# A change to a kernel

A Trainium2 kernel in raw Bass. Each change is traced through the code before it is run; then its result is given, and at the end why.

## The inputs

From the reference program:

~~~python
D_MODEL = 1024
BATCH = 1
SEQ = 1024
DEPTH = 2
CTX_LEN = 256
GRID_W = 64
HEAD_DIM = 64
ROPE_BASE = 10000.0
EPS = 1e-6
NEG_INF = -1e30
ATTN_SCALE = HEAD_DIM ** -0.5
Q_BLOCK = 128
N_EVEN = (DEPTH + 1) // 2
N_ODD = DEPTH // 2
A_HEADS = 8
A_KV_HEADS = 2
A_GROUP = A_HEADS // A_KV_HEADS
WINDOW = 128
A_WIDTH = A_HEADS * HEAD_DIM
B_HEADS = 4
B_VDIM = 2 * HEAD_DIM
B_WIDTH = B_HEADS * B_VDIM
EVEN_SPLITS = (A_WIDTH, A_KV_HEADS * HEAD_DIM, A_KV_HEADS * HEAD_DIM, A_WIDTH,
               B_HEADS * 2 * HEAD_DIM, B_HEADS * 2 * HEAD_DIM, B_WIDTH, B_WIDTH)
EVEN_IN = sum(EVEN_SPLITS)
G_HEADS = 4
G_DK = (D_MODEL // 2) // G_HEADS
G_DV = D_MODEL // G_HEADS
G_RANK = 16
G_TAU = 16.0
G_CHUNK = 64
ODD_SPLITS = (G_HEADS * G_DK, G_HEADS * G_DK, G_HEADS * G_DV, G_HEADS * G_DV, G_RANK, G_RANK)
ODD_IN = sum(ODD_SPLITS)
DEPTH_2 = 1
CHUNK = 64
N_META = 16
POOL_GROUPS = 4
POOL_WINDOWS = (2, 4, 8, 16)
POOL_WIDTH = D_MODEL // 4
CONV_WIDTH = D_MODEL // 4
def setup_inputs(seed=0):
    out = dict(first_inputs(seed))
    for name, value in second_inputs(seed + 1).items():
        if name != "x":
            out[name + "_2"] = value
    return out
def setup_inputs(seed=0):
    import zlib
    import numpy as np
    out = dict(_drawn_inputs(seed))
    spreads = {}
    factors = {'a_q_norm': 8.0,
     'a_k_norm': 8.0,
     'a_sink': 8.0,
     'b_q_norm': 4.919,
     'b_k_norm': 5.105,
     'b_lambda_q1': 44.842,
     'b_lambda_k1': 4.551,
     'b_lambda_q2': 3.817,
     'b_lambda_k2': 2.972,
     'b_subln': 3.238,
     'gla_ba_f': 3.615,
     'gla_ba_b': 3.732,
     'norm1_g_2': 3.06,
     'pool_b_2': 23.271,
     'conv_b_2': 17.583,
     'conv_ln_g_2': 17.068,
     'conv_ln_b_2': 29.606,
     'router_g_b_2': 17.62,
     'router_e_b_2': 41.978,
     'final_g_2': 8.013,
     'norm2_g_2': 6.32}
    for name, (base, spread) in spreads.items():
        noise = np.random.default_rng([zlib.crc32(name.encode()), seed]).standard_normal(out[name].shape)
        drawn = base * np.exp(spread * noise) if base else spread * noise
        out[name] = jnp.asarray(drawn.astype(out[name].dtype))
    for name, factor in factors.items():
        out[name] = (out[name] * factor).astype(out[name].dtype)
    return out
~~~

## The kernel

This version passes the check below. Parts that the changes do not touch are left out, as marked.

~~~python
# ... lines 1 to 4 stand in the diff
F32 = mybir.dt.float32
F32R = mybir.dt.float32r
BF16 = mybir.dt.bfloat16
ALU = mybir.AluOpType
ACT = mybir.ActivationFunctionType
AX = mybir.AxisListType.X
P = 128
D = 1024
KD = D // P
T = 1024
CTX = 256
META = 16
L2 = META + T
# ... lines 18 to 25 left out
CONV_K = 31
GC = 64
GH, GDK, GDV = 4, 128, 256
NE, EH = 16, 256
TILES1 = [(0, 512), (512, 512), (1024, 256)]
TILES2 = [(0, 352), (352, 352), (704, 336)]
# ... lines 32 to 34 left out
        self.par, self.con = sb("params", [P, PARAM_N]), sb("consts", [P, CONST_N])
# ... lines 36 to 86 left out
ROUTE_WIDTHS = [("before", P), ("tile_end", 7), ("tile_at", 16), ("spare_off", 16), ("tile_no", 15)]
PARAM_WIDTHS = [
# ... lines 89 to 100 left out
PARAM_AT, PARAM_N = offsets(PARAM_WIDTHS)
def col(tile, at, name, j=None, w=1):
    o, width = at[name]
    if j is None:
        return tile[:, o:o + width]
    return tile[:, o + j:o + j + w]
class Chain:
    def __init__(self, eng, sem):
        self.eng, self.sem, self.n = eng, sem, 0
# ... lines 110 to 113 left out
def phase(nc, ctx):
    mine = []
    def sb(name, shape, dt=F32):
        return ctx.enter_context(nc.sbuf_tensor(f"{name}_{nc_tag(nc)}", shape, dt))
    def ps(name, shape, dt=F32):
        return ctx.enter_context(nc.psum_tensor(f"{name}_{nc_tag(nc)}", shape, dt))
    def sem(name):
        if not name.startswith("gp_"):
            mine.append(ctx.enter_context(nc.semaphore(f"{name}_{nc_tag(nc)}")))
            return mine[-1]
        return nc.alloc_semaphore(f"{name}_{nc_tag(nc)}")
# ... lines 125 to 147 left out
def setup_phase(nc, E, dram):
    with ExitStack() as ctx:
        sb, ps, sem = phase(nc, ctx)
        tiles = sb("adaln_w", [P, KD, 3 * D])
# ... lines 152 to 163 left out
        def _(eng):
            eng.dma_start(E.par[:], dram["params"]).then_inc(loaded, 16)
# ... lines 166 to 177 left out
        def _(eng):
# ... lines 179 to 181 left out
            eng.activation(sg[:], col(E.par, PARAM_AT, "cond"), ACT.Exp, scale=-1.0).then_inc(asteps, 1)
# ... lines 183 to 185 left out
            eng.activation(rows[:, 0:3 * 512], rows_p[:, 0:3, :].rearrange("p b n -> p (b n)"), ACT.Copy).then_inc(rows_ready, 1)
        @block.vector
        def _(eng):
# ... lines 189 to 193 left out
            eng.tensor_tensor(E.sc[:], col(E.par, PARAM_AT, "cond"), sg[:], ALU.mult).then_inc(cond_ready, 1)
# ... lines 195 to 210 left out
        def _(eng):
            eng.wait_ge(cond_ready, 1)
            for i in range(KD):
                eng.wait_ge(w_in[i], 16)
                for g in range(6):
                    mm = eng.matmul(rows_p[:, g, :], E.sc[:, 2 * i:2 * i + 2], tiles[:, i, 512 * g:512 * g + 512],
                                    start=(i == 0), stop=(i == KD - 1))
            mm.then_inc(rows_done, 1)
            eng.wait_ge(rows_ready, 2)
            for f in range(3 * KD):
                mm = eng.transpose(acc[:, 2 * f:2 * f + 2], rows[:, f * P:(f + 1) * P],
                                   col(E.con, CONST_AT, "ident")[0:2, 0:2])
            mm.then_inc(mod_done, 1)
def norm_phase(nc, E, x_of, tiles, gain_of, shift_of, hi, lo, out=None, out_dram=None, wts=None):
    with ExitStack() as ctx:
        sb, ps, sem = phase(nc, ctx)
# ... lines 227 to 233 left out
        if wts:
            wts.sems(sem)
# ... lines 236 to 243 left out
        def _(eng):
# ... lines 245 to 261 left out
            for t, (off, n) in enumerate(tiles):
                for k in range(KD):
                    if out is None:
# ... lines 265 to 267 left out
                        if s is None:
                            eng.activation(hi[:, k, off:off + n], u[:, i % 4, 0:n], ACT.Copy).then_inc(hi_ready, 1)
# ... lines 270 to 328 left out
        self.first, self.last, self.gates, self.hi, self.lo = first, last, gates, hi, lo
        self.slot, self.reuse, self.needs, self.merged = slot, reuse, needs, merged
class Job:
    def __init__(self, w, k0, k1, rhs, tiles, kind, **kw):
        self.w, self.k0, self.k1, self.rhs, self.tiles, self.kind = w, k0, k1, rhs, tiles, kind
        self.a = JobArgs(**kw)
class Weights:
    def __init__(self, nc, ctx, dram, ring=3):
# ... lines 337 to 339 left out
        self.hi, self.lo = (ctx.enter_context(nc.sbuf_tensor(f"w_{n}_{tag}", [P, 2, KD * P], F32R)) for n in ("hi", "lo"))
# ... lines 341 to 345 left out
    def first_hi(self, eng):
        eng.wait_ge(self.loaded, 32)
        eng.activation(self.hi[:], self.stage[:, 0:2, :], ACT.Copy).then_inc(self.rounded, 1)
# ... lines 349 to 355 stand in the diff
        NW = max(j.w for j in jobs) + 1
        last_job = {j.w: i for i, j in enumerate(jobs)}
        kinds = {j.kind for j in jobs}
        NTmax = 1280 if "rope" in kinds or any(j.tiles[-1][0] + j.tiles[-1][1] > L2 for j in jobs) else L2
        wdram, NSTG, stage, whi, wlo = wts.dram, wts.ring, wts.stage, wts.hi, wts.lo
        acc = [ps(f"acc{i}", [P, 3, 512]) for i in range(2)]
        w_in = [sem(f"w_loaded{i}") for i in range(NSTG)]
        w_hi, w_lo, mm = sem("w_hi_ready"), sem("w_lo_ready"), sem("products")
        free = [sem(f"acc_free{i}") for i in range(2)]
        steps = sem("dve_steps")
        if spill is not None:
            spilled = sem("residual_spilled")
        out_stored = [sem(f"out_stored{i}") for i in range(2)]
        tiles_before = [sum(len(j.tiles) for j in jobs[:i]) for i in range(NJ + 1)]
        free_before = {}
# ... lines 371 to 407 left out
        if "up" in kinds:
            s1 = sb("silu_up", [P, L2])
            h2 = sb("hidden", [P, 3, 352])
            cb = sb("comb", [P, 2, L2])
            hhi, hlo = comb["hhi"], comb["hlo"]
# ... lines 413 to 416 left out
        if adaln is not None:
            flat = E.X[:].rearrange("p k n -> p (k n)")
            ring, cond = (flat[:, a:a + 2 * D].rearrange("p (b n) -> p b n", b=2) for a in (0, 2 * D))
# ... lines 420 to 429 stand in the diff
        order = {}
        for kd in ("up", "he", "down", "gate"):
            n = 0
            for i, j in enumerate(jobs):
                if j.kind == kd:
                    for t in range(len(j.tiles)):
                        order[i, t] = n
                        n += 1
        @block.sync
        def _(eng):
            if "rope" in kinds:
                eng.dma_start(tab[:], E.tables).then_inc(tab_in, 16)
            for w in range(2, NW):
# ... lines 443 to 445 left out
                if w == 8 and spill is not None:
                    eng.dma_start(spill, E.X[:, :, 0:META + T]).then_inc(spilled, 16)
            if spill is not None:
                eng.wait_ge(spilled, 16)
        @block.gpsimd
# ... lines 451 to 458 stand in the diff
                for f in range(3 * KD):
                    if f >= 2:
                        eng.wait_ge(ring_used, 2 * (f - 1))
                    eng.dma_start(ring[:, f % 2, :], adaln["w"][f]).then_inc(ring_in[f % 2], 16)
            if "gate" in kinds:
                for i, j in enumerate(jobs):
                    if j.kind == "gate":
                        for t, (off, w) in enumerate(j.tiles):
                            if i >= 1:
                                eng.wait_ge(free[(i - 1) % 2], free_before[i - 1] + t + 1)
                            eng.dma_start(gt[:, t, 0:w], j.a.gates[:, off:off + w]).then_inc(gate_in[t], 16)
            if "up" in kinds:
                for e in range(NE):
                    if e >= 2:
                        eng.wait_ge(he_ready, 6 * (e - 1))
                    eng.dma_start(cb[:, e % 2, :], comb["dram"][e:e + 1, :].to_broadcast([P, L2])).then_inc(cb_in[e % 2], 16)
        @block.scalar
        def _(eng):
            def round_w(w):
                eng.wait_ge(w_in[w % NSTG], 16 * (w // NSTG + (w % NSTG >= 2)))
                eng.activation(whi[:, w % 2, :], stage[:, w % NSTG, :], ACT.Copy).then_inc(w_hi, 1)
            def store(i):
                n, j = turn[i], jobs[i]
                width = j.tiles[-1][0] + j.tiles[-1][1]
                if j.kind == "store":
                    eng.wait_ge(free[i % 2], free_before[i] + len(j.tiles))
# ... lines 485 to 489 left out
            def out_high(i, t, src):
# ... lines 491 to 493 left out
                eng.activation(outb[:, turn[i] % 2, 0, off:off + n].bitcast(F32R), src, ACT.Copy).then_inc(out_hi, 1)
# ... lines 495 to 510 left out
            for i, j in enumerate(jobs):
                if adaln is not None and i == 1:
# ... lines 513 to 519 left out
                if last_job[j.w] == i and j.w + 2 < NW:
                    eng.wait_ge(mm, tiles_before[i + 1])
                    round_w(j.w + 2)
                a = acc[i % 2]
                for t, (off, n) in enumerate(j.tiles):
                    src = a[:, t, 0:n]
                    if j.kind == "store":
                        if t == 0 and turn[i] >= 2:
# ... lines 528 to 533 stand in the diff
                    elif j.kind == "rope":
                        if t == 0 and i != ropes[0]:
                            eng.wait_ge(out_lo, halved_tiles[i])
                        eng.wait_ge(mm, tiles_before[i] + t + 1)
                        eng.activation(sq[:, off:off + n], src, ACT.Square).then_inc(xg_ready, 1)
                        eng.activation(xg[:, off:off + n], src, ACT.Copy, scale=j.a.gain).then_inc(free[i % 2], 1)
                    elif j.kind == "decay":
                        eng.wait_ge(mm, tiles_before[i] + t + 1)
                        eng.activation(fz[:, off:off + n], src[0:FH, :], ACT.Identity,
                                       bias=col(E.par, PARAM_AT, "bforget")[0:FH, :]).then_inc(free[i % 2], 1)
                    elif j.kind == "up":
                        q = order[i, t]
                        if q >= 3:
                            eng.wait_ge(he_ready, q - 2)
                        eng.wait_ge(mm, tiles_before[i] + t + 1)
                        eng.activation(s1[:, off:off + n], src, ACT.Silu).then_inc(free[i % 2], 1)
                    elif j.kind == "he":
                        q = order[i, t]
                        if j.a.reuse is not None:
                            eng.wait_ge(mm, tiles_before[j.a.reuse + 1])
                        eng.wait_ge(he_ready, q + 1)
                        eng.activation(hhi[:, j.a.slot, off:off + n], h2[:, t, 0:n], ACT.Copy).then_inc(he_hi, 1)
                    elif j.kind == "gate" and j.a.last:
                        eng.wait_ge(gated, 6 * j.a.f + 3 + t + 1)
                        eng.activation(halves(j.a.hi[:, j.a.f, off:off + n]), merged(t, n), ACT.Copy).then_inc(m_hi, 1)
                if j.kind == "store":
                    store(i)
                if j.kind == "decay":
                    eng.wait_ge(free[i % 2], len(j.tiles))
# ... lines 563 to 574 left out
        def _(eng):
# ... lines 576 to 580 left out
            def hidden(i, j):
                e = order[i, 0] // 6
                for t, (off, n) in enumerate(j.tiles):
                    eng.wait_ge(mm, tiles_before[i] + t + 1)
                    eng.wait_ge(free[1 - i % 2], free_before[i - 1] + t + 1)
                    if order[i, t] >= 3:
                        eng.wait_ge(he_lo, order[i, t] - 2)
                    eng.tensor_tensor(h2[:, t, 0:n], acc[i % 2][:, t, 0:n], s1[:, off:off + n],
                                      ALU.mult).then_inc(free[i % 2], 1)
                if order[i, 0] % 6 == 0:
                    eng.wait_ge(cb_in[e % 2], 16 * (e // 2 + 1))
                for t, (off, n) in enumerate(j.tiles):
                    eng.wait_ge(free[i % 2], free_before[i] + t + 1)
                    eng.tensor_tensor(h2[:, t, 0:n], h2[:, t, 0:n], cb[:, e % 2, off:off + n], ALU.mult).then_inc(he_ready, 1)
                for t, (off, n) in enumerate(j.tiles):
                    eng.wait_ge(he_hi, order[i, t] + 1)
                    eng.tensor_tensor(hlo[:, j.a.slot, off:off + n], h2[:, t, 0:n],
                                      hhi[:, j.a.slot, off:off + n].bitcast(F32), ALU.subtract).then_inc(he_lo, 1)
            def log_sigmoid():
                eng.wait_ge(f_act, 3)
                chain(eng.memset(fo[:], 1.0))
                chain(eng.scalar_tensor_tensor(fz[:], fz[:], 0.0, fa[:], ALU.min, ALU.subtract))
                chain(eng.tensor_scalar(fz[:], fz[:], 1.0 / SCALE, None, ALU.mult))
            def decay_sums():
                chain(eng.tensor_tensor_scan(fa[:], fo[:], fz[:], 0.0, ALU.mult, ALU.add))
            def decay_split():
# ... lines 607 to 614 stand in the diff
            def silu_rows(step):
                if step == 0:
                    eng.wait_ge(cond_exp, 1)
                    chain(eng.tensor_scalar(ring[:], ring[:], 1.0, None, ALU.add))
                elif step == 1:
# ... lines 620 to 631 left out
            def out_low(i, t, x):
                off, n = jobs[i].tiles[t]
                eng.wait_ge(out_hi, halved_tiles[i] + t + 1)
                hi, lo = (outb[:, turn[i] % 2, h, off:off + n] for h in range(2))
                rope = jobs[i].kind == "rope"
                ins = eng.tensor_tensor(lo.bitcast(F32R), x[:, off:off + n] if rope else x, hi, ALU.subtract)
                ins.then_inc(out_lo, 1)
# ... lines 639 to 644 stand in the diff
            for i, j in enumerate(jobs):
                if last_job[j.w] == i and j.w + 2 < NW:
                    split_w(j.w + 2)
                a = acc[i % 2]
                if j.kind == "he":
                    hidden(i, j)
                    continue
                for t, (off, n) in enumerate(j.tiles):
                    src = a[:, t, 0:n]
                    if j.kind == "resid":
                        eng.wait_ge(mm, tiles_before[i] + t + 1)
                        xs = E.X[:, j.a.f, X0 + off:X0 + off + n]
                        eng.scalar_tensor_tensor(xs, src, j.a.gate_of(t), xs, ALU.mult, ALU.add).then_inc(free[i % 2], 1)
                    elif j.kind in ("add", "down"):
                        eng.wait_ge(mm, tiles_before[i] + t + 1)
                        xs = E.X[:, j.a.f, off:off + n]
                        q = order.get((i, t), 0)
                        eng.tensor_tensor(xs, src, xs, ALU.add).then_inc(free[i % 2], 1)
# ... lines 663 to 682 left out
                    elif j.kind == "gate":
                        q = order[i, t]
                        g = q // 3
                        eng.wait_ge(mm, tiles_before[i] + t + 1)
                        eng.wait_ge(gate_in[t], 16 * (g + 1))
                        m, gate, x = merged(t, n), halves(gt[:, t, 0:n]), halves(src)
                        if j.a.first:
                            if q >= 9:
                                eng.wait_ge(m_lo, q // 9 * 3 - 3 + t + 1)
                            eng.tensor_tensor(m, x, gate, ALU.mult).then_inc(free[i % 2], 1)
                            eng.wait_ge(free[i % 2], free_before[i] + t + 1)
                        else:
# ... lines 695 to 697 left out
                            eng.tensor_tensor(halves(gtmp[:, 0:n]), x, gate, ALU.mult).then_inc(free[i % 2], 1)
                            eng.wait_ge(free[i % 2], free_before[i] + t + 1)
                            eng.tensor_tensor(m, m, halves(gtmp[:, 0:n]), ALU.add).then_inc(gated, 1)
                        if j.a.last:
                            n_hi[0] += 1
                            eng.wait_ge(m_hi, n_hi[0])
                            eng.tensor_tensor(halves(j.a.lo[:, j.a.f, off:off + n]), m,
                                              halves(j.a.hi[:, j.a.f, off:off + n]).bitcast(F32),
# ... lines 706 to 711 stand in the diff
                    modulate(i - 5)
            if adaln is not None:
                for f in range(NJ - 5, 3 * KD):
# ... lines 715 to 718 left out
        def _(eng):
            pending = []
            def rope_aux(i, t):
# ... lines 722 to 724 left out
                eng.wait_ge(free[i % 2], free_before[i] + t + 1)
# ... lines 726 to 732 left out
            for i, j in enumerate(jobs):
# ... lines 734 to 736 left out
                if i >= 2:
                    eng.wait_ge(free[i % 2], free_before[i])
# ... lines 739 to 742 left out
                hi, lo, c0 = j.rhs
                nk = j.k1 - j.k0
                for k in range(nk):
                    kb = (j.k0 + k) * P
                    for lhs, rhs in ((whi, hi), (whi, lo), (wlo, hi)):
                        first, last = k == 0 and lhs is whi and rhs is hi, k == nk - 1 and lhs is wlo
                        for t, (off, n) in enumerate(j.tiles):
                            mmi = eng.matmul(a[:, t, 0:n], lhs[:, j.w % 2, kb:kb + P],
                                             rhs[:, c0 + k, off:off + n], start=first, stop=last)
                            if last:
                                mmi.then_inc(mm, 1)
# ... lines 754 to 761 left out
def split_phase(nc, E, src_dram, n_chunks, width, hi, lo, wts, ring=6, spill=None):
    half = width // 2
    pieces = [(c, off) for c in range(n_chunks) for off in (0, half)]
    with ExitStack() as ctx:
        sb, ps, sem = phase(nc, ctx)
# ... lines 767 to 771 left out
        wts.sems(sem)
        block = ctx.enter_context(nc.Block())
        @block.sync
        def _(eng):
# ... lines 776 to 781 left out
            if spill is not None:
                eng.dma_start(E.X[:, :, 0:META + T], spill).then_inc(restored, 16)
                eng.wait_ge(restored, 16)
        @block.scalar
        def _(eng):
            for i, (c, off) in enumerate(pieces):
                eng.wait_ge(loaded[i % ring], 16 * (i // ring + 1))
                eng.activation(hi[:, c, off:off + half], stage[:, i % ring, :], ACT.Copy).then_inc(rounded, 1)
# ... lines 790 to 797 left out
class Unit:
    def __init__(self, side, q0, blocks, masks=()):
        self.side, self.q0, self.blocks, self.masks = side, q0, blocks, dict(masks)
        self.at, n = [], 0
        for _, w in blocks:
            self.at.append(n)
# ... lines 804 to 806 left out
        for at, (tok, w) in zip(self.at, blocks):
# ... lines 808 to 810 left out
            else:
                self.segs.append((at, tok, w))
class Chunk:
# ... lines 814 to 820 stand in the diff
        WMAX = max(u.width for c in chunks for u in c.units)
        NB = -(-NT // P)
        NC, NK = len(chunks), len(chunks[0].k)
        qs = sb("q_stack", [P, 2, 2, NT], F32R)
        kh, kl = (sb(n, [P, 2, NK, NT], F32R) for n in ("k_hi", "k_lo"))
        if fox:
            q2 = sb("q_rows", [P, 2, 2, NT], F32R)
        vraw, v = sb("v_raw", [P, NT]), sb("v", [P, 2, NB, P])
        if not fox:
            gate = sb("gate", [P, 2, NT])
        oT = sb("o_t", [P, 2, NT])
# ... lines 832 to 841 left out
        NTB = 2 if SBK + SB1 < 6 else 1
        NOB = 8 - SBK - SB1 - NTB
        S = [ps("scores0", [P, SBK * 512]), ps("scores1", [P, SB1 * 512])]
        TB = [ps(f"transposed{i}", [P, 512]) for i in range(NTB)]
# ... lines 846 to 851 left out
        copied = [sem(f"transposed_copied{i}") for i in range(NTB)]
        ss_ready, ms_ready, root_ready = sem("o_square_ready"), sem("o_mean_ready"), sem("o_root_ready")
        gate_in = [sem(f"gate_loaded{i}") for i in range(2)]
# ... lines 855 to 864 stand in the diff
        NU = len(units)
        s_of, s_last = [], []
        for q in range(NU * (2 if diff else 1)):
            wide = units[q // 2 if diff else q][1].width > SB1 * 512
            s_of.append(0 if wide or q == 0 else 1 - s_of[-1])
            same = [p for p in range(q) if s_of[p] == s_of[q]]
            s_last.append(same[-1] if same else None)
# ... lines 872 to 874 left out
        first_unit = [sum(len(ch.units) for ch in chunks[:c]) for c in range(NC + 1)]
        outs_before = [n // per_out for n in first_unit]
        NO = NU // per_out
        QKD = 16 * (6 + 3 * NK if fox else 4 + 4 * NK)
# ... lines 879 to 904 left out
        def _(eng):
            for c, ch in enumerate(chunks):
# ... lines 907 to 922 left out
                if not fox:
# ... lines 924 to 927 left out
                if c == 0:
                    for dst, x in restore:
                        eng.dma_start(dst, x).then_inc(restored, 16)
            if restore:
                eng.wait_ge(restored, 16 * len(restore))
        @block.gpsimd
        def _(eng):
# ... lines 935 to 948 stand in the diff
                for a in range(2):
                    f, one, nf = chunks[c].frow[a]
# ... lines 951 to 953 left out
                    eng.dma_start(kl[66:68, c % 2, a, :], nf).then_inc(rows_in, 16)
                eng.wait_ge(rows_in, 128 * (c + 1))
# ... lines 956 to 973 stand in the diff
        def softmaxes(i):
            return [(2 * i + a, a) for a in range(2)] if diff else [(i, units[i][1].side)]
# ... lines 976 to 1029 left out
        def _(eng):
# ... lines 1031 to 1047 left out
            def weights(i):
                u, r = units[i][1], un[:, i % 4, :]
                eng.wait_ge(exped, per * (i + 1))
                if diff:
# ... lines 1052 to 1057 left out
                    eng.scalar_tensor_tensor(wd[:, i % 2, 0:u.width], pr[:, q1, 0:u.width], r[:, 1:2], pr[:, q0, 0:u.width],
                                             ALU.mult, ALU.add).then_inc(w_ready, 1)
# ... lines 1060 to 1065 left out
            def output(m):
# ... lines 1067 to 1070 left out
                for n in range(per_out):
                    at = HD * units[i + n][1].side
                    dst = on[:, m % 4, at:at + dv]
# ... lines 1074 to 1080 left out
            def normalise(i):
                eng.wait_ge(root_ready, i + 1)
                dst = on[:, i % 4, :]
                eng.tensor_scalar(dst, dst, un[:, i % 4, 3:4], None, ALU.mult).then_inc(on_ready, 1)
            def finish(m):
# ... lines 1086 to 1093 left out
                src = TB[g % NTB][:, 0:P]
                dst = oT[:, c % 2, u.q0:u.q0 + P]
# ... lines 1096 to 1105 left out
            def values(c, g):
# ... lines 1107 to 1112 left out
                rest = NT - 4 * g * P
# ... lines 1114 to 1117 left out
                                          T1[:, 0:full * P].rearrange("p (b f) -> p b f", f=P))
                if full < nb:
# ... lines 1120 to 1146 stand in the diff
                j = i - 1
                if j >= 0:
                    for vg in values_at[j]:
# ... lines 1150 to 1156 left out
                if j < 0:
                    continue
# ... lines 1159 to 1164 left out
                if diff:
                    output(j)
                elif j >= 1 and j % per_out == 0:
# ... lines 1168 to 1175 stand in the diff
                output(NO - 1)
            for m in outputs_after(NU - 1):
                finish(m)
        @block.tensor
        def _(eng):
            def scores(i, n):
# ... lines 1182 to 1184 left out
                if fox and i == first_unit[c]:
                    eng.wait_ge(rows_in, 128 * (c + 1))
                for q, a in softmaxes(i)[n:n + 1]:
                    if s_last[q] is not None:
# ... lines 1189 to 1218 left out
            def weights_t(i, g):
                u = units[i][1]
                src = wd[:, i % 2, :] if diff else pr[:, i % 4, :]
# ... lines 1222 to 1287 left out
def gla_phase(nc, E, dram):
    with ExitStack() as ctx:
        sb, ps, sem = phase(nc, ctx)
        NB, NX, NCB, NCH = NT1 // P, T // P, CTX // P, NT1 // GC
# ... lines 1292 to 1294 left out
        ST = flat[:, 0:2 * NX * GDV].rearrange("p (d b n) -> p d b n", d=2, n=GDV)
        OX = flat[:, 4096:8192].rearrange("p (s e n) -> p s e n", s=2, e=2)
        reset = flat[:, 8192:8192 + NT1]
        RUN = flat[:, 9472:9984].rearrange("p (d n) -> p d n", d=2)
# ... lines 1299 to 1305 left out
        QQ, KD = sb("q_decayed", [P, 2, 2, NX, 3, GC]), sb("k_decayed", [P, 2, 2, T])
# ... lines 1307 to 1434 left out
        def _(eng):
# ... lines 1436 to 1489 left out
            def states(h):
                eng.wait_ge(kq_done, 2 * h + 2)
                for n in range(NS):
                    for d in range(2):
# ... lines 1494 to 1499 left out
                        else:
                            src = RUN[:, d, :] if n < NCB else ST[:, d, n - NCB, :]
# ... lines 1502 to 1663 left out
def branch_phase(nc, E, dram, hi, lo):
    with ExitStack() as ctx:
        sb, ps, sem = phase(nc, ctx)
# ... lines 1667 to 1670 left out
        y = sb("conv_y", [P, 2, L2])
# ... lines 1672 to 1715 left out
        def _(eng):
            eng.wait_ge(pin, 32)
            for j in range(2):
# ... lines 1719 to 1721 left out
                for t, (off, n) in enumerate(TILES2):
                    mm = eng.matmul(acc[:, t, 0:n], pw[:, j, :], diff[:, off:off + n], start=True, stop=True)
# ... lines 1724 to 1726 left out
            for t, (off, n) in enumerate(TILES2):
                for j in range(2):
                    mm = eng.matmul(acc2[:, t, 0:n], ones, y[:, j, off:off + n], start=(j == 0), stop=(j == 1))
            mm.then_inc(mean_done, 1)
            eng.wait_ge(sq_ready, 1)
            for t, (off, n) in enumerate(TILES2):
                for j in range(2):
                    mm = eng.matmul(acc2[:, t, 0:n], ones, t0[:, j, off:off + n], start=(j == 0), stop=(j == 1))
# ... lines 1735 to 1778 left out
                chain(eng.scalar_tensor_tensor(t0[:, j, :], y[:, j, :], col(E.par, PARAM_AT, "conv_g", j), stat[:],
                                               ALU.mult, ALU.mult))
# ... lines 1781 to 1784 left out
NTT = T // P
# ... lines 1786 to 1788 left out
def moe_phase(nc, E, dram):
    with ExitStack() as ctx:
        sb, ps, sem = phase(nc, ctx)
        NS, R = 5, 8
# ... lines 1793 to 1816 left out
        TX, YP = ps("slots_t", [P, D]), ps("expert_out", [P, D])
        UP, HT = [ps(f"expert_up{i}", [P, 512]) for i in range(2)], ps("hidden_t", [P, 512])
        LG, POS, CNT = UP[0], UP[1], HT
        TF = [TX, YP]
# ... lines 1821 to 1851 left out
        def _(eng):
# ... lines 1853 to 1857 left out
            for n, (j, i) in enumerate(units):
                if n >= NS:
                    eng.wait_ge(w_lo, n - NS + 1)
                if j < NE:
                    src = dram["exp_w"][j][:, D * i:D * i + D]
                else:
# ... lines 1864 to 1867 left out
                    src = dram["exp_w"][bass.ds(expert[j], 1)].rearrange("e p n -> p (e n)")[:, D * i:D * i + D]
# ... lines 1869 to 2081 left out
        def _(eng):
            ident, ones = (col(E.con, CONST_AT, n) for n in ("ident", "ones"))
            before = col(rc, ROUTE_AT, "before")
            for t in range(NTT):
                if t >= 2:
                    eng.wait_ge(copied, t - 1)
                for k in range(KD):
                    mm = eng.transpose(TF[t % 2][:, P * k:P * k + P], E.X[:, k, X0 + P * t:X0 + P * t + P], ident)
                mm.then_inc(t_done, 1)
            eng.wait_ge(wr_ready, 1)
            for t in range(NTT):
                for k in range(KD):
                    mm = eng.matmul(LG[:, 20 * t:20 * t + 20], E.X[:, k, X0 + P * t:X0 + P * t + P], wr[:, k, :],
                                    start=k == 0, stop=k == KD - 1, skip_group_check=True)
            mm.then_inc(logits_done, 1)
# ... lines 2097 to 2100 left out
            for s in range(NTT):
                mm = eng.matmul(POS[:, NE * s:NE * NTT], before if s == 0 else ones, rows[:, 0:NE * (NTT - s)],
                                start=s == 0, stop=s == NTT - 1, skip_group_check=True)
            mm.then_inc(pos_done, 1)
            def slots_t(j):
# ... lines 2106 to 2108 left out
                for k in range(KD):
                    mm = eng.transpose(TX[:, P * k:P * k + P], xs[:, j % 2, P * k:P * k + P], ident)
                mm.then_inc(t_done, 1)
            def up(j, i):
                n = first_up[j] + i
                eng.wait_ge(w_lo, n + 1)
                for q in range(2):
# ... lines 2116 to 2120 left out
                    mm = eng.matmul(UP[j % 2][:], ul, wh, start=False, stop=k == KD - 1)
                mm.then_inc(used, 1)
            def down(j, c):
# ... lines 2124 to 2126 left out
                for lhs, w, first, last in ((uh, whi, c == 0, False), (uh, wlo, False, False), (ul, whi, False, c == 1)):
                    for q in range(2):
                        mm = eng.matmul(YP[:, 512 * q:512 * q + 512], lhs, w[:, n % R, 512 * q:512 * q + 512],
                                        start=first, stop=last)
                mm.then_inc(used, 1)
            slots_t(0)
            for j in range(NTILE + 1):
# ... lines 2134 to 2139 left out
                if j >= 1:
# ... lines 2141 to 2143 left out
                    for c in range(2):
                        mm = eng.transpose(HT[:, P * c:P * c + P], hid[:, (j - 1) % 2, P * c:P * c + P], ident)
                    mm.then_inc(h_t, 1)
# ... lines 2147 to 2156 left out
def build(nc, d):
    TAGS.update(n=0, used=[])
    with ExitStack() as ctx:
        def sb(name, shape, dt=F32):
            return ctx.enter_context(nc.sbuf_tensor(name, shape, dt))
        E = Shared(nc, sb, d["tables"])
# ... lines 2163 to 2165 left out
        def split_tiles(c, width):
            return [c.enter_context(nc.sbuf_tensor(f"act_{n}_{nc_tag(nc)}", [P, KD, width], F32R)) for n in ("hi", "lo")]
# ... lines 2168 to 2176 left out
        P3 = scratch("proj3", (18, P, L2))
        G3 = scratch("gates3", (24, P, L2))
        O3 = scratch("fox3", (4, P, L2))
        FR = scratch("decay_rows", (8, 6, L2), F32R)
        SX = scratch("slots_in", (SLOTS, D))
        SY = scratch("slots_out", (SLOTS, D))
        CY = scratch("conv3", (2, P, L2))
# ... lines 2184 to 2188 left out
        def out_proj(layer, o, tiles, spill=None):
            with ExitStack() as c:
                hi, lo = split_tiles(c, NT1)
                width = tiles[-1][0] + tiles[-1][1]
                wts = Weights(nc, c, d["w_out"][layer])
# ... lines 2194 to 2198 left out
        par = lambda name, j=None: col(E.par, PARAM_AT, name, j)
        with ExitStack() as c:
            hi, lo = split_tiles(c, NT1)
            order = [*range(5), *range(10, 18), 5, *range(18, 22), *range(6, 10), *range(22, 26)]
            wts = Weights(nc, c, [d["ab_w_in"][f] for f in order])
# ... lines 2204 to 2226 left out
        chunks = []
# ... lines 2228 to 2233 left out
        chunks = [Chunk([head(R1[10 + c], a) for a in range(2)], [head(R1[14 + c], a) for a in range(2)],
# ... lines 2235 to 2238 left out
        with ExitStack() as c:
            hi, lo = split_tiles(c, NT1)
            wts = Weights(nc, c, d["gla_w_in"])
            modulated(1, hi, lo, wts)
            jobs = []
            for f in range(25):
                jobs.append(Job(f, 0, KD, (hi, lo, 0), XT if f < 4 or 16 <= f < 24 else TILES1, "store",
                                func=ACT.Silu if 16 <= f < 24 else ACT.Copy, out=P2[f]))
            gemm_phase(nc, E, wts, jobs, spill=XS)
        gla_phase(nc, E, dict(
            rank=P2[24], wa_f=d["wa_f"], wa_b=d["wa_b"], q=lambda h: P2[h][:, 0:T], k=lambda h: P2[4 + h],
            v=lambda h: P2[8 + 2 * h:10 + 2 * h].rearrange("e p n -> p e n"),
            gate=lambda h: P2[16 + 2 * h:18 + 2 * h, :, 0:T].rearrange("e p n -> p e n"),
            out=lambda h: O2[2 * h:2 * h + 2].rearrange("e p n -> p e n")))
# ... lines 2253 to 2259 stand in the diff
            jobs = []
            for n, f in enumerate(order):
# ... lines 2262 to 2274 stand in the diff
            blocks = [(P * b, P) for b in range(min(i + 1, 8))] + ([(T, META)] if i == 8 else [])
            masks = {i: (3 * P, P)} if i < 8 else {7: (3 * P - 16, P), 8: (3 * P + 112, META)}
            units += [Unit(a, q0, blocks, masks) for a in range(2)]
# ... lines 2278 to 2284 stand in the diff
            mhi, mlo = split_tiles(c, L2)
            wts = Weights(nc, c, [d["w_abc"][f] for f in range(KD)] + [d["w_o"][f] for f in range(KD)], ring=2)
            split_phase(nc, E, lambda ch: O3[ch], 4, L2, hi[:, 4:8, :], lo[:, 4:8, :], wts, ring=3)
            jobs = []
            for f in range(KD):
                for b, (k0, k1) in enumerate(((0, 2), (2, 4), (4, 8))):
                    jobs.append(Job(f, k0, k1, (hi, lo, k0), TILES2, "gate", f=f, first=b == 0, last=b == 2,
                                    gates=G3[8 * b + f], hi=mhi, lo=mlo))
            jobs += [Job(KD + f, 0, KD, (mhi, mlo, 0), TILES2, "add", f=f, merged=f == 0) for f in range(KD)]
            gemm_phase(nc, E, wts, jobs)
        moe_phase(nc, E, dict(router_w=d["router_w"], route=d["route"], norm2_row=d["norm2_row"], final_row=d["final_row"], exp_w=d["exp_w"],
# ... lines 2296 to 2306 left out
def layout(i):
    f = {k: np.asarray(v) for k, v in i.items()}
    par = {
# ... lines 2310 to 2374 left out
~~~

## The check

Each version is built for the chip and then run in the instruction-level simulator with its race detector on. The run must end, and the outputs must be finite and agree with the reference within bounds. A version can fail by a data race, a semaphore race, a deadlock, NaN or inf, wrong values, a read of memory that it has not written, or a refusal by the build. The simulator fills memory that was never written with NaN and refuses most reads of bytes that still belong to an earlier tile.

## Change 1, to the kernel above

~~~diff
--- before.py
+++ after.py
@@ -1,4 +1,5 @@
 from contextlib import ExitStack
+import itertools
 import numpy as np
 import concourse.bass as bass
 from concourse import mybir
@@ -349,7 +350,7 @@
     def first_lo(self, eng):
         eng.wait_ge(self.rounded, 1)
         eng.tensor_tensor(self.lo[:], self.stage[:, 0:2, :], self.hi[:].bitcast(F32), ALU.subtract)
-def gemm_phase(nc, E, wts, jobs, comb=None, adaln=None, decay_rows=None, spill=None):
+def gemm_phase(nc, E, wts, jobs, comb=None, adaln=None, decay_rows=None, spill=None, conv_out=None):
     with ExitStack() as ctx:
         sb, ps, sem = phase(nc, ctx)
         NJ = len(jobs)
@@ -420,10 +421,15 @@
             junk = sb("mod_product", [P, D], BF16)
             ring_in, ring_used = [sem(f"gp_adaln_loaded{i}") for i in range(2)], sem("adaln_used")
             cond_in, cond_exp, cond_ready = sem("gp_cond_loaded"), sem("cond_exp"), sem("cond_ready")
+        if conv_out is not None:
+            cv, cg, cy = sb("conv_v", [P, L2]), sb("conv_g", [P, L2]), sb("conv_y", [P, L2])
+            glu = sb("glu", [P, CONV_K - 1 + L2])
+            conv_stored, conv_step = sem("gp_conv_stored"), sem("conv_step")
+            conv_jobs = {(j.kind, j.a.f): i for i, j in enumerate(jobs) if j.kind in ("conv_v", "conv_g")}
         if "decay" in kinds:
             FH = 8
             fz, fa, fo = (sb(n, [FH, L2]) for n in ("forget", "forget_exp", "ones_row"))
-            frows = sb("decay_rows", [FH, 6, L2], F32R)
+            frows = sb("decay_rows", [FH, 5, L2], F32R)
             f_act, f_done, f_stored = sem("forget_act"), sem("decay_done"), sem("gp_decay_stored")
             load_exp_ln(nc)
         block = ctx.enter_context(nc.Block())
@@ -451,8 +457,14 @@
         def _(eng):
             if "decay" in kinds:
                 eng.wait_ge(f_done, 1)
-                eng.dma_start(decay_rows, frows[:]).then_inc(f_stored, 16)
-                eng.wait_ge(f_stored, 16)
+                for a, b, n in ((0, 0, 3), (3, 2, 1), (4, 3, 2)):
+                    eng.dma_start(decay_rows[:, a:a + n, :], frows[:, b:b + n, :]).then_inc(f_stored, 16)
+                eng.wait_ge(f_stored, 48)
+            if conv_out is not None:
+                for j in range(2):
+                    eng.wait_ge(conv_step, 1 + (CONV_K + 1) * (j + 1))
+                    eng.dma_start(conv_out[j], cy[:]).then_inc(conv_stored, 16)
+                eng.wait_ge(conv_stored, 32)
             if adaln is not None:
                 eng.dma_start(cond[:], adaln["cond"].unsqueeze(0).to_broadcast([P, 2, D])).then_inc(cond_in, 16)
                 eng.wait_ge(cond_ready, 1)
@@ -528,6 +540,12 @@
                             eng.wait_ge(out_stored[turn[i] % 2], stored_before[i])
                         eng.wait_ge(mm, tiles_before[i] + t + 1)
                         eng.activation(outb[:, turn[i] % 2, 0, off:off + n], src, j.a.func).then_inc(free[i % 2], 1)
+                    elif j.kind in ("conv_v", "conv_g"):
+                        if t == 0 and j.a.f:
+                            eng.wait_ge(conv_step, 2)
+                        eng.wait_ge(mm, tiles_before[i] + t + 1)
+                        dst = cv if j.kind == "conv_v" else cg
+                        eng.activation(dst[:, off:off + n], src, j.a.func).then_inc(free[i % 2], 1)
                     elif j.kind == "split":
                         eng.wait_ge(mm, tiles_before[i] + t + 1)
                         out_high(i, t, src)
@@ -607,8 +625,9 @@
                 chain(eng.tensor_copy(frows[:, 0, :], fa[:]))
                 chain(eng.tensor_tensor(frows[:, 1, :], fa[:], frows[:, 0, :].bitcast(F32), ALU.subtract))
             def decay_row(j):
-                chain(eng.tensor_copy(frows[:, 2 + j, :], fo[:]))
-                chain(eng.tensor_scalar(frows[:, 4 + j, :], frows[:, j, :].bitcast(F32), -1.0, None, ALU.mult))
+                if j == 0:
+                    chain(eng.tensor_copy(frows[:, 2, :], fo[:]))
+                chain(eng.tensor_scalar(frows[:, 3 + j, :], frows[:, j, :].bitcast(F32), -1.0, None, ALU.mult))
                 if j:
                     eng.engine_nop().then_inc(f_done, 1)
             decay_steps = [log_sigmoid, decay_sums, decay_split, lambda: decay_row(0), lambda: decay_row(1)]
@@ -639,6 +658,27 @@
                 if not rope:
                     eng.wait_ge(out_lo, halved_tiles[i] + t + 1)
                     eng.engine_nop().then_inc(free[i % 2], 1)
+            def tap(n):
+                j, i = divmod(n, CONV_K + 1)
+                if i == 0:
+                    for kind in ("conv_v", "conv_g"):
+                        q = conv_jobs[kind, j]
+                        eng.wait_ge(free[q % 2], free_before[q] + len(jobs[q].tiles))
+                eng.wait_ge(conv_step, n + 1)
+                w = col(E.par, PARAM_AT, "conv_w", CONV_K * j + max(i - 1, 0))
+                y, x = cy[:], glu[:, max(i - 1, 0):max(i - 1, 0) + L2]
+                if i == 0:
+                    ins = eng.tensor_tensor(glu[:, CONV_K - 1:], cv[:], cg[:], ALU.mult)
+                elif i == 1:
+                    if j:
+                        eng.wait_ge(conv_stored, 16)
+                    ins = eng.tensor_scalar(y, x, w, col(E.par, PARAM_AT, "conv_b", j), ALU.mult, ALU.add)
+                else:
+                    ins = eng.scalar_tensor_tensor(y, x, w, y, ALU.mult, ALU.add)
+                ins.then_inc(conv_step, 1)
+            if conv_out is not None:
+                eng.memset(glu[:, 0:CONV_K - 1], 0.0).then_inc(conv_step, 1)
+            taps = iter(range(2 * (CONV_K + 1)))
             if "rope" in kinds:
                 eng.wait_ge(tab_in, 16)
             n_hi, n_gated = [0], [0]
@@ -706,6 +746,9 @@
                                               ALU.subtract).then_inc(m_lo, 1)
                 if "decay" in kinds and 1 <= i <= len(decay_steps):
                     decay_steps[i - 1]()
+                if conv_out is not None and i >= 5:
+                    for n in itertools.islice(taps, 3):
+                        tap(n)
                 if adaln is not None and 1 <= i < 4:
                     silu_rows(i - 1)
                 if adaln is not None and i >= 5:
@@ -814,7 +857,7 @@
     def __init__(self, q, k, v, gate, out, units, sinks=None, frow=None, vcols=None):
         self.q, self.k, self.v, self.gate, self.out, self.units = q, k, v, gate, out, units
         self.sinks, self.frow, self.vcols = sinks, frow, vcols
-def attention_phase(nc, E, NT, chunks, mode, conv=None, restore=()):
+def attention_phase(nc, E, NT, chunks, mode, restore=()):
     diff, fox, sink = mode == "diff", mode == "fox", mode == "sink"
     with ExitStack() as ctx:
         sb, ps, sem = phase(nc, ctx)
@@ -855,10 +898,6 @@
         stored = [sem(f"gp_stored{i}") for i in range(2)]
         rows_zeroed = sem("rows_zeroed")
         restored = sem("residual_restored")
-        if conv:
-            cv, cg, cy = sb("conv_v", [P, L2]), sb("conv_g", [P, L2]), sb("conv_y", [P, 2, L2])
-            glu = sb("glu", [P, CONV_K - 1 + L2])
-            conv_in, conv_out, conv_step = sem("gp_conv_loaded"), sem("gp_conv_stored"), sem("conv_step")
         load_exp_ln(nc)
         block = ctx.enter_context(nc.Block())
         units = [(c, u) for c, ch in enumerate(chunks) for u in ch.units]
@@ -935,14 +974,6 @@
             def store(c):
                 eng.wait_ge(out_ready, outs_before[c + 1])
                 eng.dma_start(chunks[c].out, oT[:, c % 2, :]).then_inc(stored[c % 2], 16)
-            def conv_loads(j):
-                if j:
-                    eng.wait_ge(conv_step, CONV_K + 2)
-                eng.dma_start(cv[:], conv["p"][2 + j]).then_inc(conv_in, 16)
-                eng.dma_start(cg[:], conv["p"][4 + j]).then_inc(conv_in, 16)
-            def conv_store(j):
-                eng.wait_ge(conv_step, 1 + (CONV_K + 1) * (j + 1))
-                eng.dma_start(conv["out"][j], cy[:, j, :]).then_inc(conv_out, 16)
             def rows(c):
                 if c >= 2:
                     eng.wait_ge(scored, first_unit[c - 1])
@@ -956,18 +987,11 @@
             if fox:
                 eng.wait_ge(rows_zeroed, 2)
                 rows(0)
-                conv_loads(0)
                 rows(1)
             for c in range(NC):
-                if fox and c == 1:
-                    conv_loads(1)
                 store(c)
                 if fox and c + 2 < NC:
                     rows(c + 2)
-                if fox and c >= NC - 2:
-                    conv_store(c - (NC - 2))
-            if fox:
-                eng.wait_ge(conv_out, 32)
             for b in range(2):
                 if NC > b:
                     eng.wait_ge(stored[b], 16 * ((NC - b + 1) // 2))
@@ -1120,27 +1144,11 @@
                     w = rest - full * P
                     ins = eng.tensor_copy(v[0:w, c % 2, 4 * g + full, :], T1[0:w, full * P:(full + 1) * P])
                 ins.then_inc(copied[number % NTB], 1)
-            def tap(n):
-                j, i = divmod(n, CONV_K + 1)
-                if i == 0:
-                    eng.wait_ge(conv_in, 32 * (j + 1))
-                eng.wait_ge(conv_step, n + 1)
-                w = col(E.par, PARAM_AT, "conv_w", CONV_K * j + max(i - 1, 0))
-                y, x = cy[:, j, :], glu[:, max(i - 1, 0):max(i - 1, 0) + L2]
-                if i == 0:
-                    ins = eng.tensor_tensor(glu[:, CONV_K - 1:], cv[:], cg[:], ALU.mult)
-                elif i == 1:
-                    ins = eng.tensor_scalar(y, x, w, col(E.par, PARAM_AT, "conv_b", j), ALU.mult, ALU.add)
-                else:
-                    ins = eng.scalar_tensor_tensor(y, x, w, y, ALU.mult, ALU.add)
-                ins.then_inc(conv_step, 1)
             if diff:
                 chain(eng.tensor_scalar(E.subln[:], col(E.par, PARAM_AT, "subln"), 1.0 - LAMBDA_INIT, None, ALU.mult))
             if fox:
                 eng.memset(q2[64:128, :, :, :].bitcast(F32), 0.0).then_inc(rows_zeroed, 1)
                 eng.memset(kl[64:128, :, :, :].bitcast(F32), 0.0).then_inc(rows_zeroed, 1)
-            if conv:
-                eng.memset(glu[:, 0:CONV_K - 1], 0.0).then_inc(conv_step, 1)
             for n in range(per):
                 maxes(0, n)
             for i in range(NU + 1):
@@ -1168,8 +1176,6 @@
                     output(j // per_out - 1)
                 if diff and j >= 1:
                     normalise(j - 1)
-                if conv and j < 2 * (CONV_K + 1):
-                    tap(j)
             if diff:
                 normalise(NU - 1)
             else:
@@ -2253,7 +2259,7 @@
         out_proj(1, O2, XT, spill=XS)
         with ExitStack() as c:
             hi, lo = split_tiles(c, L2)
-            order = [18, 0, 1, 2, 3, *range(6, 18), 4, 5, *range(19, 43)]
+            order = [18, 2, 4, 3, 5, 0, 1, *range(6, 18), *range(19, 43)]
             wts = Weights(nc, c, [d["w_in"][f] for f in order])
             norm_phase(nc, E, lambda k, off, n: E.X[:, k, off:off + n], TILES2, lambda k, t: par("norm1", k),
                        lambda k, t: None, hi, lo, wts=wts)
@@ -2262,13 +2268,17 @@
                 if f == 18:
                     jobs.append(Job(n, 0, KD, (hi, lo, 0), TILES2, "decay"))
                     continue
+                if 2 <= f < 6:
+                    kind, func = ("conv_v", ACT.Copy) if f < 4 else ("conv_g", ACT.Sigmoid)
+                    jobs.append(Job(n, 0, KD, (hi, lo, 0), TILES2, kind, func=func, f=f % 2))
+                    continue
                 if 6 <= f < 14:
                     jobs.append(Job(n, 0, KD, (hi, lo, 0), TILES2, "split", out=R3[f - 6]))
                     continue
                 out = P3[f] if f < 19 else G3[f - 19]
-                func = ACT.Sigmoid if f in (4, 5) or f >= 19 else ACT.Copy
+                func = ACT.Sigmoid if f >= 19 else ACT.Copy
                 jobs.append(Job(n, 0, KD, (hi, lo, 0), TILES2, "store", func=func, out=out))
-            gemm_phase(nc, E, wts, jobs, decay_rows=FR)
+            gemm_phase(nc, E, wts, jobs, decay_rows=FR, conv_out=CY)
         units = []
         for i in range(9):
             q0 = P * i if i < 8 else L2 - P
@@ -2278,7 +2288,7 @@
         chunks = [Chunk([head(R3[c], a) for a in range(2)], [head(R3[4 + c], a) for a in range(2)],
                         P3[14 + c], None, O3[c], units, vcols=[0, 64],
                         frow=[[FR[2 * c + a, 2 * j:2 * j + 2] for j in range(3)] for a in range(2)]) for c in range(4)]
-        attention_phase(nc, E, L2, chunks, "fox", conv=dict(p=P3, out=CY))
+        attention_phase(nc, E, L2, chunks, "fox")
         with ExitStack() as c:
             hi, lo = split_tiles(c, L2)
             branch_phase(nc, E, dict(pool_w=d["pool_w"], p2=P3, conv=CY, slots=SX), hi, lo)
~~~

### Trace

1. The hunks in order.
- Import of `itertools`; `gemm_phase` gains `conv_out`.
- New SBUF `cv`, `cg`, `cy` ([P, L2]) and `glu` ([P, 1070]), new semaphores `conv_stored` and `conv_step`, map `conv_jobs`; `frows` goes from 6 rows to 5.
- gpsimd: the decay store becomes three DMAs (`f_stored` 48), then two conv stores.
- scalar: a branch for `conv_v`/`conv_g` that writes `cv`/`cg` and increments `free`.
- vector: `decay_row` re-indexed; `tap`, the `glu` memset and the iterator `taps` added; three taps per job from i = 5.
- `attention_phase`: the conv buffers, loads, taps and stores removed.
- Caller: `order` changed, conv job kinds made, `conv_out=CY` passed, `conv=` dropped.

2. Decay rows. The list `((0, 0, 3), (3, 2, 1), (4, 3, 2))` sends destination rows 0-2 from source 0-2, row 3 from source 2, and rows 4-5 from source 3-4. Source 2 holds ones, source 3 and 4 the negatives of rows 0 and 1. The old layout was two value rows, two ones rows, two negative rows, so FR receives the same content. `f_done` still comes from `decay_row(1)`, after the `chain` calls. Three DMAs of 16 meet the wait of 48.

3. Job numbering. `order = [18, 2, 4, 3, 5, 0, 1, *range(6, 18), *range(19, 43)]` has 1 + 6 + 12 + 24 = 43 entries, each f once. Job 0 is decay, job 1 is conv_v with f = 0, job 2 conv_g with f = 0, job 3 conv_v with f = 1, job 4 conv_g with f = 1, job 5 a store. Each job owns its weight number n, so `last_job[w] == w`, and NW = 43.

4. Taps in number. `2 * (CONV_K + 1)` = 64 taps at three a job take 22 jobs, from i = 5 to i = 26; all are issued before job 42. Values of `conv_step`: memset gives 1, tap 0 gives 2, tap 31 gives 33, tap 63 gives 65. The gpsimd waits are 1 + 32 = 33 and 1 + 64 = 65, which agree.

5. Reuse of `cy` and `glu`. Tap 33 (j = 1, i = 1) rewrites `cy` after `eng.wait_ge(conv_stored, 16)`; only the first store has been issued then, since the second needs 65. Each tap waits `conv_step >= n + 1`, so the vector's own reads after writes are covered by a semaphore; the Trainium skill's VectorE page says that the DRAIN after each op does not make them safe. Tap 32 overwrites `glu` after tap 31 has incremented.

6. Reuse of `cv`/`cg`. Job 3 overwrites `cv` that tap 0 reads. The guard is `if t == 0 and j.a.f: eng.wait_ge(conv_step, 2)`. The bytes are thus protected; the value 2 arrives with tap 0. The question is whether the vector can issue tap 0 while scalar stands at job 3.

7. Scalar by hand.
- Job 0: `round_w(2)` after job 0's products; decay tiles.
- Job 1: `round_w(3)`, then `cv` tiles, `j.a.f` = 0, no conv wait.
- Job 2: `round_w(4)`, then `cg` tiles.
- Job 3: `eng.wait_ge(mm, tiles_before[4])`, `round_w(5)`, then t = 0 with `j.a.f` = 1: waits `conv_step >= 2`.
The memset has supplied only 1. `round_w(6)` stands in job 4's iteration, behind this wait in the same instruction stream.

8. Vector by hand. The loop begins with `if last_job[j.w] == i and j.w + 2 < NW: split_w(j.w + 2)`.
- i = 0..3: `split_w(2)` to `split_w(5)`; their rounded weights come from scalar iterations 0..3, before the blocked line. The decay steps run at i = 1..5.
- i = 4: `split_w(6)`.
- i = 5: `split_w(7)`, then at the end `if conv_out is not None and i >= 5`, tap 0.
So tap 0 lies behind `split_w(6)` and `split_w(7)` in the vector's stream.

9. Does `split_w(6)` need scalar's `round_w(6)`? The body of `split_w` is left out. The printed counterpart is `first_lo`: it waits `self.rounded` and computes `stage` minus `hi`. The low half is the residue of the high half in `whi`, so it must wait for `whi[:, 0, :]` to be rounded for weight 6. The rounding that increments `w_hi` is `round_w`, whose printed main-loop call is `round_w(j.w + 2)`, in scalar iteration 4 for weight 6; preloading supplies only the two slots of weights 0 and 1.

10. Could something else free scalar? Only `ins.then_inc(conv_step, 1)` in `tap` and the single memset touch `conv_step`. No tap is issued before i = 5. TensorE can finish job 4, because weights 4 and `split_w(4)` are available and `free[0]` is met by jobs 0 and 2, but that increments `mm`, not `conv_step`. The cycle is: scalar at job 3 waits for tap 0; the vector waits at i = 4 for `w_hi` of weight 6; that needs scalar at job 4.

11. Remaining places. In attention, removed waits on `conv_in` and `conv_out` go with the removed loads and stores; `rows` and `store` keep theirs. `CY` is stored before `eng.wait_ge(conv_stored, 32)` ends. The SBUF growth is 3 × 4160 + 4280 = 16760 bytes less 4160; the total cannot be formed from the printed lines.

12. Forecast. The data movement, step counts and row layout hold, and the reuse guard itself is right about the bytes. Its placement closes a cycle between scalar and vector that no schedule avoids, at job 3 of the third layer's input projection. It hangs before any conv output exists. The reservation is the unprinted `split_w`, whose dependence on `whi` follows from what it computes.

Verdict before the run: it deadlocks (chance of passing: 4 in 100).

### Result

The version deadlocked.

~~~text
DeadlockException: Deadlock detected!
simulate(): machine quiescent with 43 timeline(s) still parked — deadlock:
  core 0 I-17029: parked on SemWait { wait: SyncWait { sync_type: semaphore, id: 169, ant_name: Some("w_lo_ready_333"), wait_mode: sem_ge_imm, wait_value: Some(5), wait_reg: None }, receive_overhead_ns: 0 }
  core 0 I-17099: parked on SemWait { wait: SyncWait { sync_type: semaphore, id: 156, ant_name: Some("decay_done_354"), wait_mode: sem_ge_imm, wait_value: Some(1), wait_reg: None }, receive_overhead_ns: 8 }
  core 0 I-17147: parked on SemWait { wait: SyncWait { sync_type: semaphore, id: 158, ant_name: Some("conv_step_348"), wait_mode: sem_ge_imm, wait_value: Some(2), wait_reg: None }, receive_overhead_ns: 4 }
  core 0 I-17646: parked on SemWait { wait: SyncWait { sync_type: semaphore, id: 170, ant_name: Some("w_hi_ready_332"), wait_mode: sem_ge_imm, wait_value: Some(5), wait_reg: None }, receive_overhead_ns: 7 }
  core 0 I-18325: parked on SemWait { wait: SyncWait { sync_type: semaphore, id: 166, ant_name: Some("acc_free1_336"), wait_mode: sem_ge_imm, wait_value: Some(6), wait_reg: None }, receive_overhead_ns: 29 }
[cut]
~~~

## Trying a fix

Step 10 found the cycle: `conv_step_348` at 2 is scalar in job 3, `w_hi_ready_332` at 5 the vector wanting weight 6, the fifth rounded after the preload. `i >= 5` is at fault; taps must start once job 2 has filled `cg`, before `split_w(6)`.

~~~diff
--- before.py
+++ after.py
@@ -747,5 +747,5 @@
                 if "decay" in kinds and 1 <= i <= len(decay_steps):
                     decay_steps[i - 1]()
-                if conv_out is not None and i >= 5:
+                if conv_out is not None and i >= 2:
                     for n in itertools.islice(taps, 3):
                         tap(n)
~~~

Tap 0 now follows `split_w(4)` and needs only jobs 1 and 2, which scalar completes before its wait in job 3. The 64 taps run from i = 2 to i = 23. Tap 33, at i = 13, still follows `f_done` at i = 5, so gpsimd can reach the first conv store. No buffer or count changes. The remaining risk is a later fault that the hang hid, in left-out code that handles the new job kinds. Chance of passing: 88 in 100.

The patched version passed the check.

The run confirms that the cycle is gone under the check; the patched version was not run on a chip. The patch cures it with the guard kept. From i = 2 tap 0 waits for scalar's job 2 tiles ahead of `split_w(5)`, which itself needs `round_w(5)` from scalar's job 3. "taps must start" there is too strong: a second `cv`/`cg` pair could also serve, untested for space. Reading `w_hi_ready_332` as weight 6 rests on the left-out `split_w`.

## Why change 1 failed

Each engine's stream runs in order, as the code's loops show, so a wait is safe only if its increment needs nothing behind that wait. Before the change, the wait guarding `cv` and `cg` stood in gpsimd's `conv_loads`, with no weight rounding behind it. A chip would hang too: the Trainium skill's page on debugging hangs names an unsatisfiable set of semaphore waits as a usual cause.

The trace in hindsight. The forecast was right. Steps 7, 8 and 10 decided it and hold. Step 9 rested on the left-out body of `split_w`; the parked `w_hi_ready` wait bears it out, and so does the pass of the patched version, which only moves the start of the taps. The space doubt in step 11 is settled for the check: the failing version was built and ran to the deadlock, and the patch adds no buffer.

To carry over. When a wait on another engine is added, or the work around one is reordered, find the point at which the other engine issues the awaited increment, and check that everything ahead of it in that engine's stream can finish while the waiting engine is stopped, so without the waiting engine's own later work (here `round_w`).
